# A change to a kernel

A Trainium2 kernel in Tile for eight cores. Each change is traced through the code before it is run; then its result is given, and at the end why.

## The inputs

From the reference program:

~~~python
D_MODEL = 1024
BATCH = 1
SEQ = 1024
DEPTH = 1
HEAD_DIM = 64
A_HEADS = 8
A_WIDTH = A_HEADS * HEAD_DIM
B_HEADS = 8
B_WIDTH = B_HEADS * HEAD_DIM
B_KV = 2
B_HPG = B_HEADS // B_KV
KV_W = B_KV * HEAD_DIM
N_GATES = B_HEADS * 3
CHUNK = 128
L_CMP = 32
STRIDE_CMP = 16
CMP_HIDDEN = 256
L_SEL = 64
N_SEL = 16
WIN = 512
Q_BLOCK = 128
ROPE_THETA = 10000.0
N_GROUPS = 4
EXPERTS_PER_GROUP = 4
N_EXPERTS = N_GROUPS * EXPERTS_PER_GROUP
TOP_K_IN_GROUP = 2
D_FF_EXPERT = 512
D_PLE = 256
EPS = 1e-6
NEG = -1e30
FORCE = 1e6
OFF_Q = 2 * A_WIDTH
OFF_KV = OFF_Q + B_WIDTH
OFF_GATE = OFF_KV + 6 * KV_W
D_IN = OFF_GATE + N_GATES
kernel_name = 'hymba_gmlp_nsa_hiermoe_ple'
~~~

The reference program's inputs, by name, type and shape, before any split over the cores:

~~~text
x: bfloat16 [1, 1024, 1024]
p: bfloat16 [1, 1, 1024, 256]
norm_mix: bfloat16 [1, 1024]
w_in: bfloat16 [1, 1024, 2328]
gmlp_v_norm: bfloat16 [1, 512]
gmlp_w_s: bfloat16 [1, 8, 128, 128]
gmlp_b_s: bfloat16 [1, 8, 128]
cmp_pe_k: bfloat16 [1, 32, 64]
cmp_w1_k: bfloat16 [1, 2048, 256]
cmp_w2_k: bfloat16 [1, 256, 64]
cmp_pe_v: bfloat16 [1, 32, 64]
cmp_w1_v: bfloat16 [1, 2048, 256]
cmp_w2_v: bfloat16 [1, 256, 64]
out_norm_a: bfloat16 [1, 512]
out_norm_b: bfloat16 [1, 512]
w_o: bfloat16 [1, 1024, 1024]
norm_moe: bfloat16 [1, 1024]
router_group: bfloat16 [1, 1024, 4]
router_expert: bfloat16 [1, 1024, 16]
moe_w_gate: bfloat16 [1, 16, 1024, 512]
moe_w_up: bfloat16 [1, 16, 1024, 512]
moe_w_down: bfloat16 [1, 16, 512, 1024]
norm_ple: bfloat16 [1, 1024]
w_ple_proj: bfloat16 [1, 256, 1024]
w_ple_gate: bfloat16 [1, 1024, 1024]
norm_final: bfloat16 [1024]
~~~

## The kernel

This version passes the check below. Lines that stand in the diff are not repeated here, as marked.

~~~python
import numpy as np
import ml_dtypes
import concourse.bass as bass
from concourse import mybir
F32 = mybir.dt.float32
F16 = mybir.dt.float16
BF = mybir.dt.bfloat16
ACT = mybir.ActivationFunctionType
ALU = mybir.AluOpType
AX = mybir.AxisListType
# ... lines 11 to 16 stand in the diff
        "p": (None, None, c8, None),
        "gmlp_v_norm": (None, c8),
        "gmlp_w_s": (None, c8, None, None),
        "gmlp_b_s": (None, c8, None),
        "moe_w_gate": (None, None, None, c8),
        "moe_w_up": (None, None, None, c8),
        "moe_w_down": (None, None, c8, None),
    }
def _consts():
    P = 128
    ident = np.eye(P, dtype=np.float32)
    f16 = {}
    f16["ident"] = ident
    A = np.zeros((P, 64), np.float32)
    B = np.zeros((P, 64), np.float32)
    for m in range(64):
        A[m, m] = 1.0
        if m < 32:
            B[m + 32, m] = -1.0
        else:
            B[m - 32, m] = 1.0
    A2 = np.roll(A, 64, axis=0)
    B2 = np.roll(B, 64, axis=0)
    f16["qA"], f16["qB"] = A * 0.125, B * 0.125
    f16["kcA"], f16["kcB"] = np.concatenate([A2, A2], 1), np.concatenate([B2, B2], 1)
    f16["ksA"], f16["ksB"] = A, B
# ... lines 43 to 49 stand in the diff
    k = np.arange(P)[None, :]
    bf["maskC"] = np.where(k <= q, 0.0, NEGV)
    bf["maskW"] = np.where(k > q, 0.0, NEGV)
    t = np.arange(1024)
    end = np.arange(63) * 16 + 31
    mc = np.where(end[None, :] <= t[:, None], 0.0, NEGV)
    mcp = np.full((1024, 64), NEGV)
    mcp[:, :63] = mc
    bf["maskP"] = mcp.reshape(8, P, 64).transpose(1, 0, 2).reshape(P, 512)
    mt = np.zeros((P, 1024))
# ... lines 60 to 85 stand in the diff
        sb = es.enter_context(tc.sbuf_pool(name="sb", bufs=1))
        wk = es.enter_context(tc.sbuf_pool(name="wk", bufs=2))
        ps = es.enter_context(tc.psum_pool(name="ps", bufs=1))
        def psA(dt=F32, shape=(128, 1024)):
            return ps.tile(list(shape), dt, tag="A", name="psA", bufs=2)
        def psB(dt=F32, shape=(128, 512)):
            return ps.tile(list(shape), dt, tag="B", name="psB", bufs=4)
        mh = sb.tile([128, 128], F32, name="mh")
        nc.gpsimd.memset(mh[:], -0.5)
        def rstd(dst, src):
            nc.vector.tensor_scalar_add(dst, src, EPS)
            nc.gpsimd.tensor_tensor(dst, dst, mh[:, 0:dst.shape[1]], ALU.pow)
        x_sb = sb.tile([128, 8, 1024], BF, name="x_sb", tag="s0")
        w_in = ins["w_in"][0].rearrange("(k p) c -> p k c", p=128)
        wFr = sb.tile([128, 8, 384], BF, name="wFr", tag="a")
        wTr = sb.tile([128, 8, 195], BF, name="wTr", tag="c")
# ... lines 102 to 108 stand in the diff
        def kb(n, rows=128):
            o, w = obf[n]
            return KB[0:rows, o:o + w]
# ... lines 112 to 117 stand in the diff
        wslice(wFr[:, :, 0:64], pid * 64 + 1024, 64)
        wslice(wFr[:, :, 64:128], kvo + 1536, 64)
        wslice(wFr[:, :, 128:192], kvo + 1536 + 2 * 128, 64)
        wslice(wFr[:, :, 192:256], kvo + 1536 + 4 * 128, 64)
        wslice(wFr[:, :, 256:320], pid * 64, 64)
        wslice(wFr[:, :, 320:384], kvo + 1536 + 128, 64)
        wslice(wTr[:, :, 0:64], pid * 64 + 512, 64)
        wslice(wTr[:, :, 64:128], kvo + 1536 + 3 * 128, 64)
        wslice(wTr[:, :, 128:192], kvo + 1536 + 5 * 128, 64)
        wslice(wTr[:, :, 192:195], pid * 3 + 2304, 3)
# ... lines 128 to 134 stand in the diff
        nc.sync.dma_start(out=bsr[:], in_=ins["gmlp_b_s"][0])
        gvb = sb.tile([128, 64], BF, name="gvb")
        nc.sync.dma_start(out=gvb[:], in_=ins["gmlp_v_norm"][0:1, :].to_broadcast([128, 64]))
        w1t = sb.tile([128, 2, 16, 256], BF, name="w1t", tag="s3")
        w1 = {"k": w1t[:, 0], "v": w1t[:, 1]}
        w2 = {}
        peT = {}
        for kv in "kv":
            t = sb.tile([16, 128], BF, name="pe" + kv)
            nc.sync.dma_start(out=t[:], in_=ins["cmp_pe_" + kv][0].rearrange("(l two) d -> l (two d)", two=2))
            peT[kv] = t
            nc.sync.dma_start(out=w1[kv], in_=ins["cmp_w1_" + kv][0].rearrange("(l p) h -> p l h", p=128))
            w2[kv] = sb.tile([128, 2, 64], BF, name="w2" + kv)
            nc.sync.dma_start(out=w2[kv][:], in_=ins["cmp_w2_" + kv][0].rearrange("(a p) d -> p a d", p=128))
        xown = sb.tile([128, 1024], BF, name="xown")
        nc.sync.dma_start(out=xown[:], in_=ins["x"][0, bass.ds(pid * 128, 128), :])
        wor = sb.tile([128, 8, 1024], BF, name="wor", tag="s2")
        nc.sync.dma_start(out=wor[0:64], in_=ins["w_o"][0, 0:512, :].rearrange("(h d) c -> d h c", d=64))
        nc.sync.dma_start(out=wor[64:128], in_=ins["w_o"][0, 512:1024, :].rearrange("(h d) c -> d h c", d=64))
        gcat = sb.tile([128, 8], BF, name="gcat")
        with nc.allow_non_contiguous_dma("gain layout"):
            nc.sync.dma_start(out=gcat[0:64], in_=ins["out_norm_a"][0].rearrange("(h d) -> d h", d=64))
            nc.sync.dma_start(out=gcat[64:128], in_=ins["out_norm_b"][0].rearrange("(h d) -> d h", d=64))
        gmoe = sb.tile([128, 8], BF, name="gmoe")
        nc.sync.dma_start(out=gmoe[:], in_=ins["norm_moe"][0].rearrange("(p k) -> p k", k=8))
        gple = sb.tile([128, 8], BF, name="gple")
        nc.sync.dma_start(out=gple[:], in_=ins["norm_ple"][0].rearrange("(p k) -> p k", k=8))
        rr = sb.tile([128, 8, 20], BF, name="rr")
        nc.sync.dma_start(out=rr[:, :, 0:4], in_=ins["router_group"][0].rearrange("(p k) e -> p k e", k=8))
        nc.sync.dma_start(out=rr[:, :, 4:20], in_=ins["router_expert"][0].rearrange("(p k) e -> p k e", k=8))
        wF = sb.tile([128, 8, 384], F16, name="wF", tag="b")
        wT = sb.tile([128, 8, 195], F16, name="wT", tag="d")
        gm32 = sb.tile([128, 8], F32, name="gm32")
# ... lines 168 to 174 stand in the diff
        for n in range(8):
# ... lines 176 to 182 stand in the diff
                nc.tensor.transpose(pt[:, k], xn[:, k * 128:(k + 1) * 128], k16("ident"))
            nc.any.tensor_copy(xT[:, :, n * 128:(n + 1) * 128], pt[:])
        qs = sb.tile([64, 1024], F16, name="qs", tag="g")
        kcS = sb.tile([128, 1056], F16, name="kcS", tag="e")
# ... lines 187 to 196 stand in the diff
                nc.tensor.matmul(pz[:], lhsT=wF[:, k, u * 128:(u + 1) * 128],
                                 rhs=xT[:, k, half * 512:(half + 1) * 512], start=(k == 0), stop=(k == 7))
            return pz
        def rot(pz, half):
            sl = slice(half * 512, (half + 1) * 512)
            t1 = wk.tile([128, 512], F16, name="t1")
            t2 = wk.tile([128, 512], F16, name="t2")
            nc.vector.tensor_mul(t1[:], pz[:], cos[:, sl])
            nc.vector.tensor_mul(t2[:], pz[:], sin[:, sl])
            return t1, t2
        def rmm(name, t1, t2):
            A, B = k16(name + "A"), k16(name + "B")
            M = A.shape[1]
            pr = psB()
            nc.tensor.matmul(pr[0:M], lhsT=A, rhs=t1[:], start=True, stop=False)
            nc.tensor.matmul(pr[0:M], lhsT=B, rhs=t2[:], start=False, stop=True)
            return pr
        def shifted(S, half, pr):
            lo = half * 512
            nc.scalar.copy(S[0:64, lo:lo + 512], pr[0:64])
            if half == 0:
                nc.scalar.copy(S[64:128, 0:511], pr[64:128, 1:512])
            else:
                nc.scalar.copy(S[64:128, 511:1023], pr[64:128])
        for half in range(2):
            sl = slice(half * 512, (half + 1) * 512)
            pz = projF(0, half)
            t1, t2 = rot(pz, half)
            pr = rmm("q", t1, t2)
            nc.scalar.copy(qs[:, sl], pr[0:64])
            pr = rmm("kc", t1, t2)
            shifted(kcS, half, pr)
            pz = projF(1, half)
            t1, t2 = rot(pz, half)
            pr = rmm("ks", t1, t2)
            nc.scalar.copy(ks[:, sl], pr[0:64])
            pr = rmm("kw", t1, t2)
            nc.scalar.copy(kw[:, sl], pr[0:64])
            pz = projF(2, half)
            nc.scalar.activation(uT[:, sl], pz[0:64], ACT.Gelu_apprx_tanh)
            lo = half * 512
            nc.vector.tensor_copy(vcS[0:64, sl], pz[64:128])
            if half == 0:
# ... lines 240 to 247 stand in the diff
        for n in range(8):
            pz = psB()
            for k in range(8):
                nc.tensor.matmul(pz[:, 0:195], lhsT=xT[:, k, n * 128:(n + 1) * 128], rhs=wT[:, k],
                                 start=(k == 0), stop=(k == 7))
            nc.scalar.activation(vg[:, n], pz[:, 0:64], ACT.Gelu_apprx_tanh)
            nc.scalar.activation(gates[:, n], pz[:, 192:195], ACT.Tanh, scale=0.5)
            nc.vector.tensor_copy(va[:, n, :, 0:64], pz[:, 64:192].rearrange("p (b d) -> p b d", b=2))
            jv = wk.tile([128, 64], F32, name="jv")
            nc.vector.scalar_tensor_tensor(jv[:], vg[:, n], 1.0 / 512.0, vg[:, n], ALU.mult, ALU.mult,
                                           accum_out=ssv[:, n:n + 1])
        nc.vector.tensor_scalar(gates[:], gates[:], 0.5, 0.5, ALU.mult, ALU.add)
        ssall = sb.tile([128, 8, 8], F32, name="ssall")
        with tc.collective(replica_groups=GROUPS, shared_outs=[ssall[:]], sems=1) as cc:
            (recv,) = cc.sems
            cc.remote_dma_broadcast_einops(ssall[:], ssv[:], remote_sem=recv, repeat="R p f -> S p R f")
            cc.wait_inc(recv, 16, acquire=[ssall[:]])
        wgu = sb.tile([128, 2, 16, 8, 64], BF, name="wgu")
        wd = sb.tile([128, 8, 1024], BF, name="wd")
        for e in range(16):
            nc.sync.dma_start(out=wgu[:, 0, e], in_=ins["moe_w_gate"][0, e].rearrange("(p k) f -> p k f", k=8))
            nc.sync.dma_start(out=wgu[:, 1, e], in_=ins["moe_w_up"][0, e].rearrange("(p k) f -> p k f", k=8))
        for e in range(2):
            nc.sync.dma_start(out=wd[64 * e:64 * e + 64], in_=ins["moe_w_down"][0].rearrange("(pr two) f d -> two f pr d", two=2)[e])
        kc = sb.tile([64, 64], F16, name="kc")
        vc = sb.tile([64, 65], F16, name="vc")
        nc.vector.memset(vc[:, 64:65], 1.0)
        for kv, S in (("k", kcS), ("v", vcS)):
            pp = psB(BF, (128, 16))
            nc.tensor.transpose(pp[:], peT[kv][:], kb("ident", 16)[:, 0:16])
            nc.vector.tensor_copy(S[:, 1024:1056:2], pp[:])
            g = sb.tile([128, 2, 63], F16, name="gc" + kv)
            for hh in range(2):
                ph = psB(F32, (128, 65))
                for l in range(16):
                    nc.tensor.matmul(ph[:], lhsT=w1[kv][:, l, hh * 128:(hh + 1) * 128],
                                     rhs=S[:, 2 * l:2 * l + 1025:16], start=(l == 0), stop=(l == 15))
                bc = wk.tile([128, 1], F32, name="bc")
                nc.vector.tensor_copy(bc[:], ph[:, 64:65])
                nc.scalar.activation(g[:, hh], ph[:, 0:63], ACT.Gelu_apprx_tanh, bias=bc[:])
            po = psB(F32, (64, 64))
            if kv == "k":
                for hh in range(2):
                    nc.tensor.matmul(po[:, 0:63], lhsT=w2[kv][:, hh], rhs=g[:, hh], start=(hh == 0), stop=(hh == 1))
                nc.vector.tensor_copy(kc[:, 0:63], po[:, 0:63])
            else:
# ... lines 294 to 300 stand in the diff
        nc.vector.tensor_mul(wsT[:], pw[:], kb("trilT"))
# ... lines 302 to 308 stand in the diff
            pm = psB(F32, (64, 512))
# ... lines 310 to 316 stand in the diff
            qi = qs[:, i * 128:(i + 1) * 128]
            nm = wk.tile([128, 3], F32, name="nm")
            nm16 = wk.tile([128, 3], F16, name="nm16")
            j0 = max(0, i - 4)
            blocks = {0: list(range(0, i + 1)), 1: list(range(j0, i + 1))}
            for b, K in ((0, ks), (1, kw)):
                js = blocks[b]
                S = psA()
                c = 0
                w = len(js) * 128
                while c < w:
                    cw = min(512, w - c)
                    has_diag = c + cw == w
                    has_far = b == 1 and i >= 4 and c == 0
                    nc.tensor.matmul(S[:, c:c + cw], lhsT=qi, rhs=K[:, js[0] * 128 + c:js[0] * 128 + c + cw],
                                     start=True, stop=not (has_diag or has_far))
                    if has_far:
                        nc.tensor.matmul(S[:, 0:128], lhsT=kb("ident"), rhs=kb("maskW"), start=False,
                                         stop=not has_diag)
                    if has_diag:
                        nc.tensor.matmul(S[:, w - 128:w], lhsT=kb("ident"), rhs=kb("maskC"), start=False, stop=True)
                    c += cw
                nc.vector.tensor_reduce(nm[:, b:b + 1], S[:, 0:w], AX.X, ALU.max, negate=True)
            Sc = psB()
            nc.tensor.matmul(Sc[:, 0:63], lhsT=qi, rhs=kc[:, 0:63], start=True, stop=False)
            nc.tensor.matmul(Sc[:, 0:63], lhsT=kb("ident"), rhs=kb("maskP")[:, i * 64:i * 64 + 63], start=False, stop=True)
            nc.vector.tensor_reduce(nm[:, 2:3], Sc[:, 0:63], AX.X, ALU.max, negate=True)
            nc.vector.tensor_scalar_min(nm16[:], nm[:], 60000.0)
            po = psB(F32, (128, 3, 65))
# ... lines 346 to 352 stand in the diff
                    for a, j in enumerate(part):
                        o = ST[:, a * 128:(a + 1) * 128]
                        masked = j == i or (b == 1 and j == i - 4)
                        nc.tensor.matmul(o, lhsT=K[:, j * 128:(j + 1) * 128], rhs=qi, start=True, stop=False)
                        nc.tensor.matmul(o, lhsT=nb, rhs=k16("ident"), start=False, stop=not masked)
                        if masked:
                            nc.tensor.matmul(o, lhsT=kb("maskC" if j == i else "maskW"), rhs=kb("ident"),
                                             start=False, stop=True)
                    nc.scalar.activation(PT[:, c:c + len(part)], ST[:, 0:len(part) * 128].rearrange("p (a q) -> p a q", q=128), ACT.Exp)
                for a, j in enumerate(js):
                    nc.tensor.matmul(po[:, b], lhsT=PT[:, a], rhs=va[:, j, b], start=(a == 0), stop=(a == len(js) - 1))
            STc = psB()
            nc.tensor.matmul(STc[0:63, 0:128], lhsT=kc[:, 0:63], rhs=qi, start=True, stop=False)
            nc.tensor.matmul(STc[0:63, 0:128], lhsT=nm16[:, 2:3].to_broadcast([128, 63]), rhs=k16("ident"), start=False, stop=False)
            nc.tensor.matmul(STc[0:63, 0:128], lhsT=kb("ident", 63)[:, 0:63], rhs=kb("maskPT", 63)[:, i * 128:(i + 1) * 128], start=False, stop=True)
            PTc = wk.tile([64, 128], F16, name="PTc")
            nc.scalar.activation(PTc[0:63], STc[0:63, 0:128], ACT.Exp)
            nc.tensor.matmul(po[:, 2], lhsT=PTc[0:63], rhs=vc[0:63], start=True, stop=True)
            co = wk.tile([128, 3], F32, name="co")
            nc.vector.tensor_scalar_max(co[:], po[:, :, 64], 1e-30)
            nc.vector.reciprocal(co[:], co[:])
            nc.vector.tensor_mul(co[:, 0:2], co[:, 0:2], gates[:, i, 1:3])
            nc.vector.tensor_mul(co[:, 2:3], co[:, 2:3], gates[:, i, 0:1])
            oa_ = wk.tile([128, 64], F32, name="oa_")
            oq = wk.tile([128, 64], F16, name="oq")
            nc.vector.tensor_scalar_mul(oa_[:], po[:, 0, 0:64], co[:, 0:1])
            nc.vector.scalar_tensor_tensor(oa_[:], po[:, 1, 0:64], co[:, 1:2], oa_[:], ALU.mult, ALU.add)
            nc.vector.scalar_tensor_tensor(oq[:], po[:, 2, 0:64], co[:, 2:3], oa_[:], ALU.mult, ALU.add)
            pt = psB(F16, (128, 128))
            nc.tensor.transpose(pt[64:128], oq[:], k16("ident"))
# ... lines 383 to 395 stand in the diff
                                           rearrange="R p S f -> S p R f")
# ... lines 397 to 419 stand in the diff
            ss = sb.tile([128, 1], F32, name="ss" + nm_)
            rs = sb.tile([128, 1], F32, name="rs" + nm_)
            junk = wk.tile([128, 1024], BF, name="junk")
            nc.scalar.activation(junk[:], src, ACT.Square, scale=1.0 / 32.0, accum_out=ss[:])
            rstd(rs[:], ss[:])
            return rs
        rs1 = norm_rstd(h32[:], "h")
        hn = sb.tile([128, 1024], F32, name="hn", tag="f0")
        nc.vector.tensor_scalar_mul(hn[:], h32[:], rs1[:])
        hnT32 = sb.tile([128, 8, 128], F32, name="hnT32", tag="f1")
        gmo32 = sb.tile([128, 8], F32, name="gmo32")
# ... lines 431 to 445 stand in the diff
        pL = psB(F32, (128, 20))
        for k in range(8):
            nc.tensor.matmul(pL[:], lhsT=hnT32[:, k], rhs=rr32[:, k], start=(k == 0), stop=(k == 7))
        lg = sb.tile([128, 20], F32, name="lg")
        nc.vector.tensor_copy(lg[:], pL[:])
        gm = sb.tile([128, 1], F32, name="gm")
        nc.vector.tensor_reduce(gm[:], lg[:, 0:4], AX.X, ALU.max)
        ngm = sb.tile([128, 1], F32, name="ngm")
        nc.vector.tensor_scalar_mul(ngm[:], gm[:], -1.0)
# ... lines 455 to 462 stand in the diff
        m8 = sb.tile([128, 8], F32, name="m8")
        lmf = lm[:].rearrange("p a b -> p (a b)")
        nc.vector.max(m8[:], lmf)
        nm1 = sb.tile([128, 1], F32, name="nm1")
        nc.vector.tensor_scalar_mul(nm1[:], m8[:, 0:1], -1.0)
        ee = sb.tile([128, 16], F32, name="ee")
        nc.scalar.activation(ee[:], lmf, ACT.Exp, bias=nm1[:])
        cm = sb.tile([128, 16], F32, name="cm")
        s2 = sb.tile([128, 1], F32, name="s2")
# ... lines 472 to 511 stand in the diff
            nc.tensor.transpose(pq[:, a], pown[:, a * 128:(a + 1) * 128], kb("ident"))
        pTt = sb.tile([128, 2, 128], BF, name="pTt")
        nc.vector.tensor_copy(pTt[:], pq[:])
        pp = psA()
        for half in range(2):
            for a in range(2):
                nc.tensor.matmul(pp[:, half * 512:(half + 1) * 512], lhsT=pTt[:, a], rhs=wpp[:, a, half * 512:(half + 1) * 512],
                                 start=(a == 0), stop=(a == 1))
# ... lines 520 to 528 stand in the diff
        rs2 = norm_rstd(h2[:], "p")
        hp = sb.tile([128, 1024], BF, name="hp", tag="c")
        nc.vector.tensor_scalar_mul(hp[:], h2[:], rs2[:])
        pT2 = psB(BF, (128, 8, 128))
        for k in range(8):
            nc.tensor.transpose(pT2[:, k], hp[:, k::8], kb("ident"))
        hpT = sb.tile([128, 8, 128], BF, name="hpT", tag="d")
        gpl32 = sb.tile([128, 8], F32, name="gpl32")
        nc.vector.tensor_copy(gpl32[:], gple[:])
        nc.vector.tensor_mul(hpT[:], pT2[:], gpl32[:, :, None].to_broadcast([128, 8, 128]))
        pg = psA()
        for half in range(2):
            for k in range(8):
                nc.tensor.matmul(pg[:, half * 512:(half + 1) * 512], lhsT=hpT[:, k], rhs=wpg[:, k, half * 512:(half + 1) * 512],
                                 start=(k == 0), stop=(k == 7))
        gt = sb.tile([128, 1024], F32, name="gt", tag="f0")
        nc.scalar.activation(gt[:], pg[:], ACT.Sigmoid)
        nc.vector.tensor_mul(gt[:], gt[:], ppj[:])
        nc.vector.tensor_add(h2[:], h2[:], gt[:])
        rs3 = norm_rstd(h2[:], "f")
        fo = sb.tile([128, 1024], BF, name="fo", tag="h")
        nc.vector.scalar_tensor_tensor(fo[:], h2[:], rs3[:], gfb[:], ALU.mult, ALU.mult)
        fA = sb.tile([128, 8, 1024], BF, name="fA", tag="s0")
        with tc.collective(replica_groups=GROUPS, shared_outs=[fA[:]], sems=1) as cc:
            (recv,) = cc.sems
            cc.remote_dma_broadcast_einops(fA[:], fo[:], remote_sem=recv, repeat="R p f -> S p R f")
            cc.wait_inc(recv, 16, acquire=[fA[:]])
        nc.sync.dma_start(out=outs[0][0].rearrange("(n p) d -> p n d", p=128), in_=fA[:])
~~~

## The check

Each version is built for the chip and then run in the instruction-level simulator with its race detector on. The run must end, and the outputs must be finite and agree with the reference within bounds. A version can fail by a data race, a semaphore race, a deadlock, NaN or inf, wrong values, a read of memory that it has not written, or a refusal by the build. The simulator fills memory that was never written with NaN and refuses most reads of bytes that still belong to an earlier tile. Tile gives a tile its slot at its first write; tiles of one tag take their slots in the order in which the code first writes them, while other ready work may be reordered; a deadlock over slots is found when the kernel is built. The race detector takes semaphore waits and drains, with what follows from them, as order. Queue order serves between TensorE's matmuls and transposes, except in the row-tile case below; on another engine it does not order a compute instruction's write after an earlier compute instruction's read, whatever the distance. It also counts as data races, when nothing orders them, two engines on one PSUM bank and 32-partition quadrant, reads included; two matmuls from different row tiles of one tiling mode into one bank and quadrant; and two Pool instructions in which different Q7 cores both read or both write the same 16 partitions, the cores being counted from each operand's start partition. A wait on an engine's compute instruction covers its earlier compute instructions. Most reads of SBUF or PSUM bytes last written under another tensor's name are refused, padding included.

## Change 1, to the kernel above

~~~diff
--- before.py
+++ after.py
@@ -11,6 +11,7 @@
 GROUPS = [list(range(8))]
 EPS = 1e-6
 NEGV = -1e30
+NT = 11
 def input_shard_spec():
     c8 = ("core_a", "core_b", "hbm")
     return {
@@ -43,7 +44,7 @@
     f16["kwA"], f16["kwB"] = A2, B2
     inv = 1.0 / (10000.0 ** (np.arange(32, dtype=np.float64) / 32.0))
     ang = np.arange(1024, dtype=np.float64)[None, :] * inv[np.arange(P) % 32][:, None]
-    f16["cos"], f16["sin"] = np.cos(ang), np.sin(ang)
+    csn = np.concatenate([np.cos(ang), np.sin(ang)], 1).astype(np.float16)
     bf = {}
     bf["ident"] = ident
     q = np.arange(P)[:, None]
@@ -60,26 +61,38 @@
     mt[:63] = mc.T
     bf["maskPT"] = mt
     bf["trilT"] = (q <= k).astype(np.float32)
-    blk = np.zeros((P, P))
-    blk[:64, :64] = 1.0 / 512
-    blk[64:, 64:] = 1.0 / 512
+    blk = np.zeros((P, 2))
+    blk[:64, 0] = 1.0 / 512
+    blk[64:, 1] = 1.0 / 512
     bf["blk"] = blk
-    bf["ones"] = np.ones((P, 64))
+    bf["ones"] = np.ones((P, P))
+    bf["U"] = (q < k).astype(np.float32)
+    f16["iota"] = np.broadcast_to(np.arange(P), (P, P))
+    f16["iota16"] = np.broadcast_to(np.arange(P) % 16, (P, P))
+    f16["E"] = (q % 16 == k % 16).astype(np.float32)
+    f16["E2"] = (q // 16 == np.arange(8)[None, :]).astype(np.float32)
+    f32 = {}
+    f32["ident"] = ident
+    f32["tok"] = np.arange(8)[None, :] * 128 + q
+    f32["m128"] = np.broadcast_to(np.arange(8) * 128, (P, 8))
+    f32["iota11"] = np.broadcast_to(np.arange(NT), (P, NT))
+    f32["one"] = np.ones((P, 4))
     def pack(d, dt):
         off, cols = {}, 0
         for n, a in d.items():
             off[n] = (cols, a.shape[1])
             cols += a.shape[1]
         return np.ascontiguousarray(np.concatenate(list(d.values()), 1).astype(dt)), off
-    return pack(f16, np.float16), pack(bf, ml_dtypes.bfloat16)
+    return csn, pack(f16, np.float16), pack(bf, ml_dtypes.bfloat16), pack(f32, np.float32)
 def kernel(tc, ins, outs):
     nc = tc.nc
-    (c16, o16), (cbf, obf) = _consts()
+    ccs, (c16, o16), (cbf, obf), (c32, o32) = _consts()
     pid = nc.partition_id()
     kvo = nc.s_assert_within(pid >> 2, 0, 1) * 64
+    dcs = nc.inline_tensor(ccs, name="constcs")
     d16 = nc.inline_tensor(c16, name="const16")
     dbf = nc.inline_tensor(cbf, name="constbf")
-    did = nc.inline_tensor(np.eye(128, dtype=np.float32), name="const32")
+    did = nc.inline_tensor(c32, name="const32")
     import contextlib
     es = contextlib.ExitStack()
     with es:
@@ -102,7 +115,10 @@
         gmix = sb.tile([128, 8], BF, name="gmix")
         K16 = sb.tile([128, c16.shape[1]], F16, name="K16")
         KB = sb.tile([128, cbf.shape[1]], BF, name="KB")
-        id32 = sb.tile([128, 128], F32, name="id32")
+        K32 = sb.tile([128, c32.shape[1]], F32, name="K32")
+        def k32(n):
+            o, w = o32[n]
+            return K32[:, o:o + w]
         def k16(n, rows=128):
             o, w = o16[n]
             return K16[0:rows, o:o + w]
@@ -112,6 +128,8 @@
         xr = ins["x"][0].rearrange("(n p) d -> p n d", p=128)
         nc.sync.dma_start(out=x_sb[:, 0:2], in_=xr[:, 0:2])
         nc.sync.dma_start(out=K16[:], in_=d16[:, :])
+        KCS = sb.tile([128, 2048], F16, name="KCS", tag="cs")
+        nc.sync.dma_start(out=KCS[:], in_=dcs[:, :])
         nc.sync.dma_start(out=gmix[:], in_=ins["norm_mix"][0].rearrange("(k p) -> p k", p=128))
         def wslice(dst, off, n):
             nc.sync.dma_start(out=dst, in_=w_in[:, :, bass.ds(off, n)])
@@ -128,7 +146,7 @@
         for i in range(1, 4):
             nc.sync.dma_start(out=x_sb[:, 2 * i:2 * i + 2], in_=xr[:, 2 * i:2 * i + 2])
         nc.sync.dma_start(out=KB[:], in_=dbf[:, :])
-        nc.sync.dma_start(out=id32[:], in_=did[:, :])
+        nc.sync.dma_start(out=K32[:], in_=did[:, :])
         wsr = sb.tile([128, 128], BF, name="wsr")
         nc.sync.dma_start(out=wsr[:], in_=ins["gmlp_w_s"][0, 0])
         bsr = sb.tile([1, 128], BF, name="bsr")
@@ -168,7 +186,7 @@
         nc.vector.tensor_copy(gm32[:], gmix[:])
         for k in range(8):
             nc.vector.tensor_scalar_mul(wF[:, k], wFr[:, k], gm32[:, k:k + 1])
-            nc.gpsimd.tensor_scalar_mul(wT[:, k], wTr[:, k], gm32[:, k:k + 1])
+            nc.vector.tensor_scalar_mul(wT[:, k], wTr[:, k], gm32[:, k:k + 1])
         xT = sb.tile([128, 8, 1024], F16, name="xT", tag="s1")
         ssx = sb.tile([128, 8], F32, name="ssx")
         rsx = sb.tile([128, 8], F32, name="rsx")
@@ -176,7 +194,7 @@
             junk = wk.tile([128, 1024], BF, name="junk")
             nc.scalar.activation(junk[:], x_sb[:, n], ACT.Square, scale=1.0 / 32.0, accum_out=ssx[:, n:n + 1])
             rstd(rsx[:, n:n + 1], ssx[:, n:n + 1])
-            xn = wk.tile([128, 1024], F16, name="xn")
+            xn = wk.tile([128, 1024], F16, name="xn", tag="w2k", bufs=3)
             nc.vector.tensor_scalar_mul(xn[:], x_sb[:, n], rsx[:, n:n + 1])
             pt = psB(F16, (128, 8, 128))
             for k in range(8):
@@ -187,10 +205,10 @@
         vcS = sb.tile([128, 1056], F16, name="vcS", tag="f")
         ks = sb.tile([64, 1024], F16, name="ks", tag="h")
         kw = sb.tile([64, 1024], F16, name="kw", tag="i")
-        uT = sb.tile([64, 1024], F16, name="uT")
+        uT = sb.tile([64, 1024], F16, name="uT", tag="j")
         for S in (kcS, vcS):
             nc.vector.memset(S[64:128, 1023:1024], 0.0)
-        cos, sin = k16("cos"), k16("sin")
+        cos, sin = KCS[:, 0:1024], KCS[:, 1024:2048]
         def projF(u, half):
             pz = psB()
             for k in range(8):
@@ -240,8 +258,8 @@
                 nc.vector.tensor_copy(vcS[64:128, 0:511], pz[64:128, 1:512])
             else:
                 nc.vector.tensor_copy(vcS[64:128, 511:1023], pz[64:128])
-        vg = sb.tile([128, 8, 64], F32, name="vg")
-        va = sb.tile([128, 8, 2, 65], F16, name="va")
+        vg = sb.tile([128, 8, 64], F32, name="vg", tag="l")
+        va = sb.tile([128, 8, 2, 65], F16, name="va", tag="n")
         gates = sb.tile([128, 8, 3], F32, name="gates")
         ssv = sb.tile([128, 8], F32, name="ssv")
         nc.vector.memset(va[:, :, :, 64:65], 1.0)
@@ -294,7 +312,7 @@
                 for hh in range(2):
                     nc.tensor.matmul(po[0:63], lhsT=g[:, hh], rhs=w2[kv][:, hh], start=(hh == 0), stop=(hh == 1))
                 nc.vector.tensor_copy(vc[0:63, 0:64], po[0:63])
-        catT = sb.tile([128, 1024], F16, name="catT")
+        catT = sb.tile([128, 1024], F16, name="catT", tag="k")
         pw = psB(BF, (128, 128))
         nc.tensor.transpose(pw[:], wsr[:], kb("ident"))
         wsT = sb.tile([128, 128], BF, name="wsT")
@@ -302,7 +320,7 @@
         rsv = sb.tile([128, 8], F32, name="rsv")
         nc.vector.reduce_sum(rsv[:], ssall[:].rearrange("p r n -> p n r"), axis=AX.X)
         rstd(rsv[:], rsv[:])
-        vn = sb.tile([128, 8, 64], F16, name="vn")
+        vn = sb.tile([128, 8, 64], F16, name="vn", tag="m")
         for n in range(8):
             nc.vector.scalar_tensor_tensor(vn[:, n], vg[:, n], rsv[:, n:n + 1], gvb[:], ALU.mult, ALU.mult)
         for half in range(2):
@@ -310,7 +328,7 @@
             for j in range(4):
                 n = half * 4 + j
                 nc.tensor.matmul(pm[:, j * 128:(j + 1) * 128], lhsT=vn[:, n], rhs=wsT[:], start=True, stop=False)
-                nc.tensor.matmul(pm[:, j * 128:(j + 1) * 128], lhsT=kb("ones", 1), rhs=bsr[:], start=False, stop=True)
+                nc.tensor.matmul(pm[:, j * 128:(j + 1) * 128], lhsT=kb("ones", 1)[:, 0:64], rhs=bsr[:], start=False, stop=True)
             sl = slice(half * 512, (half + 1) * 512)
             nc.vector.tensor_mul(catT[0:64, sl], pm[:], uT[:, sl])
         for i in range(8):
@@ -346,7 +364,7 @@
             for b, K in ((0, ks), (1, kw)):
                 js = blocks[b]
                 nb = nm16[:, b:b + 1].to_broadcast([128, 128])
-                PT = wk.tile([128, 8, 128], F16, name="PT")
+                PT = wk.tile([128, 8, 128], F16, name="PT", tag="w2k", bufs=3)
                 for c in range(0, len(js), 4):
                     part = js[c:c + 4]
                     ST = psB()
@@ -383,13 +401,13 @@
             nc.scalar.copy(catT[64:128, i * 128:(i + 1) * 128], pt[64:128])
         wpg = sb.tile([128, 8, 1024], BF, name="wpg", tag="s3")
         nc.sync.dma_start(out=wpg[:], in_=ins["w_ple_gate"][0].rearrange("(p k) c -> p k c", k=8))
-        wpp = sb.tile([128, 2, 1024], BF, name="wpp")
+        wpp = sb.tile([128, 2, 1024], BF, name="wpp", tag="cs")
         nc.sync.dma_start(out=wpp[:], in_=ins["w_ple_proj"][0].rearrange("(a p) c -> p a c", p=128))
         pown = sb.tile([128, 256], BF, name="pown")
         nc.sync.dma_start(out=pown[:], in_=ins["p"][0, 0])
         gfb = sb.tile([128, 1024], BF, name="gfb", tag="i")
         nc.sync.dma_start(out=gfb[:], in_=ins["norm_final"][None, :].to_broadcast([128, 1024]))
-        rc = sb.tile([128, 8, 128], F16, name="rc")
+        rc = sb.tile([128, 8, 128], F16, name="rc", tag="m")
         with tc.collective(replica_groups=GROUPS, shared_outs=[rc[:]], sems=1) as cc:
             (recv,) = cc.sems
             cc.remote_dma_broadcast_einops(rc[:], catT[:].rearrange("p (s t) -> p s t", s=8), remote_sem=recv,
@@ -397,23 +415,25 @@
             cc.wait_inc(recv, 16, acquire=[rc[:]])
         gc32 = sb.tile([128, 8], F32, name="gc32")
         nc.vector.tensor_copy(gc32[:], gcat[:])
-        wo = sb.tile([128, 8, 1024], F16, name="wo", tag="s1")
-        for h in range(8):
-            nc.gpsimd.tensor_scalar_mul(wo[:, h], wor[:, h], gc32[:, h:h + 1])
         sq = sb.tile([128, 8, 128], BF, name="sq", tag="e")
         nc.vector.tensor_mul(sq[:], rc[:], rc[:])
-        pss = psB(F32, (128, 128))
+        pss = psB(F32, (128, 2))
         for h in range(8):
-            nc.tensor.matmul(pss[:], lhsT=kb("blk"), rhs=sq[:, h], start=(h == 0), stop=(h == 7))
-        rsc = sb.tile([128, 128], F32, name="rsc")
-        rstd(rsc[:], pss[:])
+            nc.tensor.matmul(pss[:], lhsT=sq[:, h], rhs=kb("blk"), start=(h == 0), stop=(h == 7))
+        rc2 = sb.tile([128, 2], F32, name="rc2")
+        rstd(rc2[:], pss[:])
+        rc16 = sb.tile([128, 2, 64], F16, name="rc16")
+        nc.vector.tensor_copy(rc16[:], rc2[:, :, None].to_broadcast([128, 2, 64]))
+        prb = psB(F32, (128, 128))
+        nc.tensor.matmul(prb[:], lhsT=rc16[:].rearrange("p a b -> p (a b)"), rhs=k16("ident"), start=True, stop=True)
         catn = sb.tile([128, 8, 128], F16, name="catn", tag="f")
-        nc.vector.tensor_mul(catn[:], rc[:], rsc[:, None, :].to_broadcast([128, 8, 128]))
+        for h in range(8):
+            nc.vector.scalar_tensor_tensor(catn[:, h], rc[:, h], gc32[:, h:h + 1], prb[:], ALU.mult, ALU.mult)
         pH = psA()
         for half in range(2):
             for h in range(8):
                 nc.tensor.matmul(pH[:, half * 512:(half + 1) * 512], lhsT=catn[:, h],
-                                 rhs=wo[:, h, half * 512:(half + 1) * 512], start=(h == 0), stop=(h == 7))
+                                 rhs=wor[:, h, half * 512:(half + 1) * 512], start=(h == 0), stop=(h == 7))
         h32 = sb.tile([128, 1024], F32, name="h32", tag="b")
         nc.vector.tensor_add(h32[:], pH[:], xown[:])
         def norm_rstd(src, nm_):
@@ -431,15 +451,15 @@
         nc.vector.tensor_copy(gmo32[:], gmoe[:])
         pT = psA(F32, (128, 8, 128))
         for k in range(8):
-            nc.tensor.transpose(pT[:, k], hn[:, k::8], id32[:])
+            nc.tensor.transpose(pT[:, k], hn[:, k::8], k32("ident"))
         nc.vector.tensor_mul(hnT32[:], pT[:], gmo32[:, :, None].to_broadcast([128, 8, 128]))
-        hnTb = sb.tile([128, 8, 128], BF, name="hnTb", tag="g")
-        nc.vector.tensor_copy(hnTb[:], hnT32[:])
-        hnA = sb.tile([128, 8, 8, 128], BF, name="hnA", tag="s0")
+        hnTb = sb.tile([128, 128, 8], BF, name="hnTb", tag="g")
+        nc.vector.tensor_copy(hnTb[:].rearrange("p t k -> p k t"), hnT32[:])
+        hnA = sb.tile([128, 1024, 8], BF, name="hnA", tag="s0")
         with tc.collective(replica_groups=GROUPS, shared_outs=[hnA[:]], sems=1) as cc:
             (recv,) = cc.sems
-            cc.remote_dma_broadcast_einops(hnA[:].rearrange("p r k t -> p r (k t)"), hnTb[:].rearrange("p k t -> p (k t)"), remote_sem=recv,
-                                           repeat="R p f -> S p R f")
+            cc.remote_dma_broadcast_einops(hnA[:].rearrange("p (r t) k -> p r (t k)", r=8), hnTb[:].rearrange("p t k -> p (t k)"),
+                                           remote_sem=recv, repeat="R p f -> S p R f")
             cc.wait_inc(recv, 16, acquire=[hnA[:]])
         rr32 = sb.tile([128, 8, 20], F32, name="rr32")
         nc.vector.tensor_copy(rr32[:], rr[:])
@@ -455,8 +475,14 @@
         eg = sb.tile([128, 4], F32, name="eg")
         sg_ = sb.tile([128, 1], F32, name="sg_")
         nc.scalar.activation(eg[:], lg[:, 0:4], ACT.Exp, bias=ngm[:], accum_out=sg_[:])
+        rt = sb.tile([128, 8], F32, name="rt")
+        ge = sb.tile([128, 4], F32, name="ge")
+        nc.vector.tensor_scalar(ge[:], lg[:, 0:4], gm[:], None, ALU.is_ge)
+        gs = sb.tile([128, 4], F32, name="gs")
+        nc.vector.tensor_tensor_scan(gs[:], k32("one"), ge[:], 0.0, ALU.mult, ALU.add)
+        nc.vector.scalar_tensor_tensor(rt[:, 0:4], gs[:], 1.5, ge[:], ALU.is_lt, ALU.mult)
         pen = sb.tile([128, 4], F32, name="pen")
-        nc.vector.tensor_scalar(pen[:], lg[:, 0:4], gm[:], -1e30, ALU.is_lt, ALU.mult)
+        nc.vector.tensor_scalar(pen[:], rt[:, 0:4], 1.0, 1e30, ALU.subtract, ALU.mult)
         lm = sb.tile([128, 4, 4], F32, name="lm")
         nc.vector.tensor_tensor(lm[:], lg[:, 4:20].rearrange("p (a b) -> p a b", a=4),
                                 pen[:, :, None].to_broadcast([128, 4, 4]), ALU.add)
@@ -472,40 +498,118 @@
         nc.vector.scalar_tensor_tensor(cm[:], lmf, m8[:, 1:2], ee[:], ALU.is_ge, ALU.mult, accum_out=s2[:])
         nc.vector.tensor_mul(s2[:], s2[:], sg_[:])
         nc.vector.reciprocal(s2[:], s2[:])
-        nc.vector.tensor_scalar_mul(cm[:], cm[:], s2[:])
-        cmA = sb.tile([128, 8, 16], F32, name="cmA")
-        with tc.collective(replica_groups=GROUPS, shared_outs=[cmA[:]], sems=1) as cc:
+        c4 = sb.tile([128, 4], F32, name="c4")
+        nc.vector.reduce_sum(c4[:], cm[:].rearrange("p (a b) -> p b a", a=4), axis=AX.X)
+        nc.vector.tensor_scalar_mul(rt[:, 4:8], c4[:], s2[:])
+        rtA = sb.tile([128, 8, 8], F32, name="rtA")
+        with tc.collective(replica_groups=GROUPS, shared_outs=[rtA[:]], sems=1) as cc:
             (recv,) = cc.sems
-            cc.remote_dma_broadcast_einops(cmA[:], cm[:], remote_sem=recv, repeat="R p f -> S p R f")
-            cc.wait_inc(recv, 16, acquire=[cmA[:]])
-        yA = sb.tile([128, 8, 1024], BF, name="yA", tag="s1")
+            cc.remote_dma_broadcast_einops(rtA[:], rt[:], remote_sem=recv, repeat="R p f -> S p R f")
+            cc.wait_inc(recv, 16, acquire=[rtA[:]])
+        I32 = mybir.dt.int32
+        U16 = mybir.dt.uint16
+        M9 = sb.tile([128, 9, 4], BF, name="M9")
+        nc.vector.memset(M9[:, 8], 0.0)
+        nc.vector.tensor_copy(M9[:, 0:8], rtA[:, :, 0:4])
+        pR = psB(F32, (128, 9, 4))
+        nc.tensor.matmul(pR[:], lhsT=kb("U"), rhs=M9[:], start=True, stop=False)
         for r in range(8):
-            py = psA()
-            for g in range(4):
-                p1 = psB(F32, (128, 2, 4, 64))
-                for k in range(8):
-                    nc.tensor.matmul(p1[:], lhsT=hnA[:, r, k], rhs=wgu[:, :, 4 * g:4 * g + 4, k, :], start=(k == 0), stop=(k == 7))
-                sg = wk.tile([128, 4, 64], F32, name="sg")
-                nc.scalar.activation(sg[:], p1[:, 0], ACT.Silu)
-                nc.vector.tensor_mul(sg[:], sg[:], cmA[:, r, 4 * g:4 * g + 4, None].to_broadcast([128, 4, 64]))
-                hd = wk.tile([128, 4, 64], BF, name="hd")
-                nc.vector.tensor_mul(hd[:], p1[:, 1], sg[:])
-                pt = psB(BF, (128, 2, 128))
-                hdf = hd[:].rearrange("p a b -> p (a b)")
+            nc.tensor.matmul(pR[:, r + 1:9], lhsT=kb("ones"), rhs=M9[:, r:r + 1].to_broadcast([128, 8 - r, 4]),
+                             start=False, stop=(r == 7))
+        cmp = sb.tile([128, 4, 8], F32, name="cmp")
+        nc.vector.tensor_tensor(cmp[:], pR[:, 8, :, None].to_broadcast([128, 4, 8]),
+                                k32("m128")[:, None, :].to_broadcast([128, 4, 8]), ALU.is_gt)
+        nt = sb.tile([128, 4], F32, name="nt")
+        nc.vector.reduce_sum(nt[:], cmp[:], axis=AX.X)
+        cs = sb.tile([128, 4], F32, name="cs")
+        nc.vector.tensor_tensor_scan(cs[:], k32("one"), nt[:], 0.0, ALU.mult, ALU.add)
+        gcmp = sb.tile([128, NT, 3], F32, name="gcmp")
+        nc.vector.tensor_tensor(gcmp[:], k32("iota11")[:, :, None].to_broadcast([128, NT, 3]),
+                                cs[:, None, 0:3].to_broadcast([128, NT, 3]), ALU.is_ge)
+        gj = sb.tile([128, NT], F32, name="gj")
+        nc.vector.reduce_sum(gj[:], gcmp[:], axis=AX.X)
+        gji = sb.tile([128, NT], I32, name="gji")
+        nc.vector.tensor_copy(gji[:], gj[:])
+        base = sb.tile([128, 4], F32, name="base")
+        nc.vector.tensor_sub(base[:], cs[:], nt[:])
+        sl4 = sb.tile([128, 8, 4], F32, name="sl4")
+        nc.vector.scalar_tensor_tensor(sl4[:], base[:, None, :].to_broadcast([128, 8, 4]), 128.0, pR[:, 0:8], ALU.mult, ALU.add)
+        nc.vector.tensor_mul(sl4[:], sl4[:], rtA[:, :, 0:4])
+        slot = sb.tile([128, 8], F32, name="slot")
+        nc.vector.reduce_sum(slot[:], sl4[:], axis=AX.X)
+        si = sb.tile([128, 8], I32, name="si")
+        nc.vector.tensor_copy(si[:], slot[:])
+        sp = sb.tile([128, 4, 8], I32, name="sp")
+        nc.vector.tensor_single_scalar(sp[:, 0], si[:], 15, ALU.bitwise_and)
+        nc.vector.tensor_single_scalar(sp[:, 1], si[:], 4, ALU.arith_shift_right)
+        nc.vector.tensor_single_scalar(sp[:, 2], si[:], 127, ALU.bitwise_and)
+        nc.vector.tensor_single_scalar(sp[:, 3], si[:], 7, ALU.arith_shift_right)
+        sf = sb.tile([128, 4, 8], F32, name="sf")
+        nc.vector.tensor_copy(sf[:], sp[:])
+        Aw = sb.tile([128, 8, 128], F16, name="Aw", tag="j")
+        Cw = sb.tile([128, 8, 88], F16, name="Cw", tag="l")
+        Ap = sb.tile([128, 8, 128], F16, name="Ap", tag="k")
+        pI = psB(F32, (128, 88))
+        for r in range(8):
+            nc.vector.tensor_scalar(Aw[:, r], k16("iota16"), sf[:, 0, r:r + 1], None, ALU.is_equal)
+            nc.vector.tensor_scalar(Cw[:, r], k16("iota")[:, 0:88], sf[:, 1, r:r + 1], k32("tok")[:, r:r + 1], ALU.is_equal, ALU.mult)
+            nc.tensor.matmul(pI[:], lhsT=Aw[:, r], rhs=Cw[:, r], start=(r == 0), stop=(r == 7))
+        idx = sb.tile([128, 88], U16, name="idx")
+        nc.vector.tensor_scalar_mul(idx[:], pI[:], 4.0)
+        J = sb.tile([128, 8, NT], F16, name="J", tag="n")
+        nc.vector.tensor_tensor(J[:], k32("iota11")[:, None, :].to_broadcast([128, 8, NT]),
+                                sf[:, 3, :, None].to_broadcast([128, 8, NT]), ALU.is_equal)
+        Cp = sb.tile([128, 8, NT, 4], F16, name="Cp")
+        nc.vector.tensor_tensor(Cp[:], J[:, :, :, None].to_broadcast([128, 8, NT, 4]),
+                                rtA[:, :, None, 4:8].to_broadcast([128, 8, NT, 4]), ALU.mult)
+        pC = psB(F32, (128, NT, 4))
+        for r in range(8):
+            nc.vector.tensor_scalar(Ap[:, r], k16("iota"), sf[:, 2, r:r + 1], None, ALU.is_equal)
+            nc.tensor.matmul(pC[:], lhsT=Ap[:, r], rhs=Cp[:, r], start=(r == 0), stop=(r == 7))
+        cS = sb.tile([128, NT, 4], F32, name="cS")
+        nc.vector.tensor_copy(cS[:], pC[:])
+        S8 = sb.tile([128, 8, 8], F16, name="S8")
+        nc.vector.tensor_tensor(S8[:], k16("E2")[:, None, :].to_broadcast([128, 8, 8]), slot[:, :, None].to_broadcast([128, 8, 8]), ALU.mult)
+        pU = psB(F32, (128, 64))
+        nc.tensor.matmul(pU[:], lhsT=k16("E"), rhs=S8[:], start=True, stop=True)
+        idxU = sb.tile([128, 64], U16, name="idxU")
+        nc.vector.tensor_scalar_mul(idxU[:], pU[:], 4.0)
+        yT = sb.tile([128, NT * 128, 8], BF, name="yT", tag="s1")
+        hnV = hnA[:].rearrange("p t k -> p (t k)").bitcast(F32).rearrange("p (t k) -> p t k", k=4)
+        for j in range(NT):
+            gr = nc.tensor.value_load(gji[0:1, j:j + 1], min_val=0, max_val=3)
+            xg = wk.tile([128, 128, 8], BF, name="xg", tag="w2k", bufs=3)
+            nc.gpsimd.indirect_copy(xg[:].rearrange("p t k -> p (t k)").bitcast(F32).rearrange("p (t k) -> p t k", k=4), hnV,
+                                    idx[:, 8 * j:8 * j + 8], True)
+            p1 = psB(F32, (128, 2, 4, 64))
+            for k in range(8):
+                nc.tensor.matmul(p1[:], lhsT=xg[:, :, k], rhs=wgu[:, :, bass.ds(gr * 4, 4), k, :], start=(k == 0), stop=(k == 7))
+            sg = wk.tile([128, 4, 64], F32, name="sg")
+            nc.scalar.activation(sg[:], p1[:, 0], ACT.Silu)
+            nc.vector.tensor_mul(sg[:], sg[:], cS[:, j, :, None].to_broadcast([128, 4, 64]))
+            hd = wk.tile([128, 4, 64], BF, name="hd")
+            nc.vector.tensor_mul(hd[:], p1[:, 1], sg[:])
+            pt = psB(BF, (128, 2, 128))
+            hdf = hd[:].rearrange("p a b -> p (a b)")
+            for a in range(2):
+                nc.tensor.transpose(pt[:, a], hdf[:, a * 128:(a + 1) * 128], kb("ident"))
+            hT = wk.tile([128, 2, 128], BF, name="hT")
+            nc.any.tensor_copy(hT[:], pt[:])
+            py = psA(F32, (128, 8, 128))
+            for kk in range(8):
                 for a in range(2):
-                    nc.tensor.transpose(pt[:, a], hdf[:, a * 128:(a + 1) * 128], kb("ident"))
-                hT = wk.tile([128, 2, 128], BF, name="hT")
-                nc.any.tensor_copy(hT[:], pt[:])
-                for a in range(2):
-                    for half in range(2):
-                        nc.tensor.matmul(py[:, half * 512:(half + 1) * 512], lhsT=hT[:, a],
-                                         rhs=wd[:, 2 * g + a, half * 512:(half + 1) * 512],
-                                         start=(g == 0 and a == 0), stop=(g == 3 and a == 1))
-            nc.any.tensor_copy(yA[:, r], py[:])
-        yr = sb.tile([128, 8, 1024], BF, name="yr", tag="s2")
+                    nc.tensor.matmul(py[:, kk], lhsT=wd[:, bass.ds(gr * 2 + a, 1), kk * 128:(kk + 1) * 128].rearrange("p a b -> p (a b)"), rhs=hT[:, a],
+                                     start=(a == 0), stop=(a == 1))
+            nc.any.tensor_copy(yT[:, j * 128:(j + 1) * 128].rearrange("p t k -> p k t"), py[:])
+        yA = sb.tile([128, 8, 128, 8], BF, name="yA", tag="s0")
+        yV = yT[:].rearrange("p t k -> p (t k)").bitcast(F32).rearrange("p (t k) -> p t k", k=4)
+        for r in range(8):
+            nc.gpsimd.indirect_copy(yA[:, r].rearrange("p t k -> p (t k)").bitcast(F32).rearrange("p (t k) -> p t k", k=4), yV,
+                                    idxU[:, 8 * r:8 * r + 8], True)
+        yr = sb.tile([128, 8, 128, 8], BF, name="yr", tag="s2")
         with tc.collective(replica_groups=GROUPS, shared_outs=[yr[:]], sems=1) as cc:
             (recv,) = cc.sems
-            cc.remote_dma_broadcast_einops(yr[:], yA[:], remote_sem=recv, rearrange="R p S f -> S p R f")
+            cc.remote_dma_broadcast_einops(yr[:].rearrange("p r t k -> p r (t k)"), yA[:].rearrange("p r t k -> p r (t k)"), remote_sem=recv, rearrange="R p S f -> S p R f")
             cc.wait_inc(recv, 16, acquire=[yr[:]])
         pq = psB(BF, (128, 2, 128))
         for a in range(2):
@@ -520,9 +624,9 @@
         ppj = sb.tile([128, 1024], F32, name="ppj", tag="a")
         nc.any.tensor_copy(ppj[:], pp[:])
         py = psA()
-        for half in range(2):
+        for kk in range(8):
             for r in range(8):
-                nc.tensor.matmul(py[:, half * 512:(half + 1) * 512], lhsT=kb("ident"), rhs=yr[:, r, half * 512:(half + 1) * 512],
+                nc.tensor.matmul(py[:, kk * 128:(kk + 1) * 128], lhsT=yr[:, r, :, kk], rhs=kb("ident"),
                                  start=(r == 0), stop=(r == 7))
         h2 = sb.tile([128, 1024], F32, name="h2", tag="f1")
         nc.vector.tensor_add(h2[:], py[:], h32[:])
~~~

### Trace

1. The diff in order, without judgement.
- Constants: `NT = 11`; cos/sin move from K16 into `KCS` (4096 bytes, pool `sb`, tag `"cs"`); `blk` becomes [128,2]; `ones`, `U`, `iota`, `iota16`, `E`, `E2` and an f32 pack `K32` are added.
- `wT` scaling moves from Pool to Vector. `xn`, `PT` and later `xg` share `wk` tag `"w2k"`, bufs=3.
- New `sb` tags: `j` (uT, Aw), `l` (vg, Cw), `n` (va, J), `k` (catT, Ap), `m` (vn, rc), `cs` (KCS, wpp).
- Output norm: `pss` becomes [128,2]; `rc16` and `prb` are new, `wo` is removed, `wor` is read directly.
- `hnTb`/`hnA` go token-major. Routing gives `rt`, gathered into `rtA`.
- Dense MoE is replaced by slot computation (`pR`, `nt`, `cs`, `gji`, `slot`), index building (`idx`, `idxU`), 11 gathered tiles, and a gather back into `yA`.
- The last sum over `yr` uses `yr[:, r, :, kk]` as the stationary operand.

2. Output norm. `lhsT=sq[:, h], rhs=kb("blk")` gives [token, half], the mean square over 512 for each half. `rc16` repeats each value 64 times, and the matmul with the identity gives `prb[(a b), t]`. The Vector step reads `rc` and `gc32` from SBUF and only `prb` from PSUM, so the limit of one PSUM tensor input (the Trainium skill, "PSUM — Partial Sum Buffer") holds. Each row of `catn[:, h]` carries its gain, as `wo` did. Values agree.

3. Is a group chosen twice on a tie? `gs` is a running sum of `ge`, and `gs < 1.5` times `ge` keeps only the first one. `pen` is 0 or -1e30, both finite. `c4` sums over groups, and the unchosen ones contribute zero after the exponential and comparison. One group and four weights per token: closed.

4. Prefix counts in `pR`. The first matmul covers all 36 columns with start=True. Trip r=0 adds to columns 1..8, r=3 to 4..8, r=7 to column 8 alone. Column r holds tokens of earlier ranks plus the strict prefix, and column 8 the total. The accumulation sits alone in its `psB` bank. The number of tiles is at most 8 + 3 = 11, so slots end at 1407, and 1407 >> 4 = 87 fits 88 columns.

5. Do the indices survive 16 bits? Token ids up to 1023 and slots up to 1407 are exact in F16, which is exact to 2048. `idx` reaches 4092 and `idxU` 5628, in units of F32 elements over rows of four. Slot s is found at partition s % 16, column s // 16, so columns 8j..8j+7 hold tile j. Empty slots get token 0 with weight 0 in `cS`. The Trainium skill does not say how `indirect_copy` counts its index; the factor 4 is consistent with the views.

6. Expert tiles. `gr` lies in 0..3, so `ds(gr*4, 4)` ends at 16 and `ds(gr*2 + a, 1)` at 8. `wd` holds pairs of experts in 128 rows, which matches the halves of `hdf`. `py[:, kk]` runs two matmuls per 128-column group; a later start in the same bank clears bits, not finished data. Column c of `yT` is d = kk*128 + p, and the final matmul puts that back at `kk*128`. Values line up.

7. Shared tags, one at a time. `j`: uT is last read for `catT`, before Aw. `k`: catT is last read by the first collective, before Ap. `l`: vg is last read for `vn`. `m`: vn is last read by `pm`, before `rc`. `n`: va is last read by the attention matmuls. `s1`: xT is finished before yT. `s0`: hnA is last read by the eleventh gather, and yA is first written after yT is complete. `s2`: wor is last read by `pH`, before yr. None of these holds anything up.

8. `w2k` in `wk` repeats the name `"w2" + kv` of a tile in `sb`. Do the two share slots? They are in different pools, so no.

9. Tag `cs`. KCS is `tag="cs"`, wpp is `tag="cs"`, both in `sb` with bufs=1. Routing then has `cs = sb.tile([128, 4], F32, name="cs")`, in the same pool and without a tag. What is its tag? An untagged tile takes its name as tag: where `name=` is given, as here, the name decides, not the variable that holds the tile. The third tile of tag `cs` is therefore this one.

10. Order of first writes in the tag: KCS (DMA), wpp (DMA, before the `rc` collective), then `cs` by `tensor_tensor_scan(cs[:], k32("one"), nt[:], ...)`. With one slot, `cs` must wait until wpp is released. The reads of wpp are the matmuls into `pp`, with `rhs=wpp[:, a, half * 512:...]`, printed after the `yr` collective.

11. Could those matmuls be moved ahead of the scan? Their data are `pTt` and wpp, which do not need `cs`. But `pp = psA()` is a tile of PSUM tag A, and the 11 `py = psA(...)` of the expert loop come before it in first-write order. The first `py` matmul uses `gr`, loaded from `gji`, which comes from `gj`, `gcmp` and `cs[:, None, 0:3]`. `pq` is likewise a `psB` tile behind `p1`, itself indexed by `gr`. So `pp` cannot be written before `py`, and `py` cannot be written before `cs`.

12. The cycle is: `cs` waits for wpp's release; the release waits for the `pp` matmuls; `pp` waits for `py`; `py` waits for `cs`. No slot number breaks it, as the tag has one.

13. Space: s1 grows by 6144 bytes, while `id32` gives way to `K32` and several tiles fold into shared tags. The growth is small.

14. Weighing. The slot cycle is certain on every schedule and would be found when the kernel is built, before any value is computed. The less certain place is the index convention of `indirect_copy` and its legality, which the printed lines do not contradict. The forecast is a deadlock over the slot of tag `cs`.

Verdict before the run: it deadlocks (chance of passing: 8 in 100).

### Result

The version deadlocked.

~~~text
concourse.bass_interp.DeadlockException: Deadlock detected!
Tile cs_1481 (needed by I-1482, InstTensorScalarPtr from kernel.py::525) is waiting for a slot of tag 'cs' (without tag= or offset=, a tile's tag is its name) of pool 'sb' (bufs=1); all of that tag's slots are held by wpp_1328.
If the tiles on a line above must be live at the same time, raise bufs= for their tag or give some of them another tag.
Core 0, ins I-1484, InstTensorTensor from kernel.py::527 deadlocked waiting for instruction I-1482, InstTensorScalarPtr from kernel.py::525 to complete in instruction I-1484
Core 0, ins I-1486, InstTensorReduce from kernel.py::530 deadlocked waiting for instruction I-1484, InstTensorTensor from kernel.py::527 to complete in instruction I-1486
Core 0, ins I-1488, InstTensorCopy from kernel.py::532 deadlocked waiting for instruction I-1486, InstTensorReduce from kernel.py::530 to complete in instruction I-1488
Core 0, ins I-1490, InstTensorTensor from kernel.py::534 deadlocked waiting for instruction I-1482, InstTensorScalarPtr from kernel.py::525 to complete in instruction I-1490
Core 0, ins I-1492, InstTensorScalarPtr from kernel.py::536 deadlocked waiting for instruction I-1490, InstTensorTensor from kernel.py::534 to complete in instruction I-1492
Core 0, ins I-1493, InstTensorTensor from kernel.py::537 deadlocked waiting for instruction I-1492, InstTensorScalarPtr from kernel.py::536 to complete in instruction I-1493
Core 0, ins I-1495, InstTensorReduce from kernel.py::539 deadlocked waiting for instruction I-1493, InstTensorTensor from kernel.py::537 to complete in instruction I-1495
Core 0, ins I-1497, InstTensorCopy from kernel.py::541 deadlocked waiting for instruction I-1495, InstTensorReduce from kernel.py::539 to complete in instruction I-1497
Core 0, ins I-1499, InstTensorScalarPtr from kernel.py::543 deadlocked waiting for instruction I-1497, InstTensorCopy from kernel.py::541 to complete in instruction I-1499
[cut]
~~~

## Trying a fix

Steps 9 to 12 found this fault: Tile cs_1481, needed by I-1482 at line 525, is the untagged scan result, and wpp_1328 holds the one slot of tag 'cs' in pool 'sb'. The small tile needs another tag; that of the finished, equal-sized `gs` adds no space.

~~~diff
--- before.py
+++ after.py
@@ -522,5 +522,5 @@
         nt = sb.tile([128, 4], F32, name="nt")
         nc.vector.reduce_sum(nt[:], cmp[:], axis=AX.X)
-        cs = sb.tile([128, 4], F32, name="cs")
+        cs = sb.tile([128, 4], F32, name="cs", tag="gs")
         nc.vector.tensor_tensor_scan(cs[:], k32("one"), nt[:], 0.0, ALU.mult, ALU.add)
         gcmp = sb.tile([128, NT, 3], F32, name="gcmp")
~~~

`gs` is last read when `rt[:, 0:4]` is formed, and `rt` is gathered before `nt` and the scan, so `cs` waits only for work behind it. wpp keeps its slot until `pp`. The untagged `s2` also shares a tag, with wor and yr, but its uses end between theirs. What remains is what the deadlock hid: the index convention of `indirect_copy`, the run-time expert slices and a tight SBUF total. Chance of passing: 66 in 100.

The patched version passed the check.

The run confirms that the slot of tag `cs` was the fault and that nothing behind it fails the check; the patched version was not run on a chip. The patch cures the fault and gives up nothing: the last read of `gs` feeds `rt`, and through `rtA` and `nt` the scan, so the shared slot adds no order in effect. A tag of its own for the tile, under an unused name, would also break the cycle.

## Why change 1 failed

A tile without a tag takes its name as tag, as the message states, and shares slots with every tile of its pool whose explicit tag is that word. With one buffer, the later first write waits for the earlier tile's last reader; if that reader needs the later tile, no schedule exists.

In the kernel before the change `wpp` had no explicit tag and no tile was named `cs`.

The build stops while the instructions are being ordered, so no program exists and nothing reaches a chip.

The trace in hindsight. The forecast of the trace was right, and steps 9 to 12 decided it. Two slips elsewhere do not bear on the outcome: step 1 lists `ones` among the added constants, where the diff only widens it from 64 to 128 columns, and step 7 says that `catT` is last read by "the first collective", where that is the `rc` collective and the `ssall` collective comes before it. Step 7 also leaves out of its `s2` entry the untagged tile `s2` of the routing, which takes its turn in that slot between `wor` and `yr` without a cycle. The message confirms what step 9 said about the default tag. The patched version also settles for the simulator the open doubt in steps 5 and 14 about `indirect_copy`, since its lines are unchanged there.

To carry over. When a change gives a tile an explicit tag or adds an untagged tile, compare the explicit tags with the names of the untagged tiles in the same pool. Where two match, check whether the earlier tile's last reader depends on the first write of the later tile that needs its slot: with bufs=1 that is the next tile of the tag.
